# A change to a kernel

A Trainium2 kernel in Tile. Each change is traced through the code before it is run; then its result is given, and at the end why.

## The inputs

From the reference program:

~~~python
D_MODEL = 2048
BATCH = 1
SEQ = 256
DEPTH = 1
CHUNK = 64
Q_BLOCK = 128
EPS = 1e-6
ROPE_THETA = 10000.0
RET_HEADS = 8
RET_QK_DIM = 128
RET_V_DIM = 256
RET_QK_W = RET_HEADS * RET_QK_DIM
RET_V_W = RET_HEADS * RET_V_DIM
MLA_HEADS = 16
Q_LORA = 512
KV_LORA = 512
QK_NOPE = 128
QK_ROPE = 64
V_HEAD = 128
MLA_QK_DIM = QK_NOPE + QK_ROPE
MLA_V_W = MLA_HEADS * V_HEAD
D_FF = 4 * D_MODEL
IN_SPLITS = (RET_QK_W, RET_QK_W, RET_V_W, RET_V_W, Q_LORA, KV_LORA, QK_ROPE, D_MODEL, D_MODEL)
N_IN = sum(IN_SPLITS)
kernel_name = "hybrid_retention_mla_gated_encoder"
_drawn_inputs = setup_inputs
def setup_inputs(seed: int = 0) -> dict:
    key = jax.random.key(seed)
    ks = jax.random.split(key, 20)
    f32 = jnp.float32
    def nrm(k, shape, fan_in):
        return jax.random.normal(k, shape, f32) * (fan_in ** -0.5)
    def gain(k, shape):
        return 1.0 + 0.02 * jax.random.normal(k, shape, f32)
    x = jax.random.normal(ks[0], (BATCH, SEQ, D_MODEL), f32)
    start = jax.random.randint(ks[1], (BATCH, 1), 0, 4096, dtype=jnp.int32)
    positions = (start + jnp.arange(SEQ, dtype=jnp.int32)[None, :]).astype(jnp.int32)
    return {
        "x": x,
        "positions": positions,
        "norm_mix_g": gain(ks[2], (DEPTH, D_MODEL)),
        "w_in": nrm(ks[3], (DEPTH, D_MODEL, N_IN), D_MODEL),
        "ret_norm_g": gain(ks[4], (DEPTH, RET_V_W)),
        "w_ret_o": nrm(ks[5], (DEPTH, RET_V_W, D_MODEL), RET_V_W),
        "q_a_norm_g": gain(ks[6], (DEPTH, Q_LORA)),
        "w_q_b": nrm(ks[7], (DEPTH, Q_LORA, MLA_HEADS * MLA_QK_DIM), Q_LORA),
        "kv_a_norm_g": gain(ks[8], (DEPTH, KV_LORA)),
        "w_kv_b": nrm(ks[9], (DEPTH, KV_LORA, MLA_HEADS * (QK_NOPE + V_HEAD)), KV_LORA),
        "w_mla_o": nrm(ks[10], (DEPTH, MLA_V_W, D_MODEL), MLA_V_W),
        "w_out": nrm(ks[11], (DEPTH, D_MODEL, D_MODEL), D_MODEL),
        "norm_mlp_g": gain(ks[12], (DEPTH, D_MODEL)),
        "w_up": nrm(ks[13], (DEPTH, D_MODEL, D_FF), D_MODEL),
        "w_down": nrm(ks[14], (DEPTH, D_FF, D_MODEL), D_FF),
        "norm_f_g": gain(ks[15], (D_MODEL,)),
    }
def setup_inputs(seed=0):
    import zlib
    import numpy as np
    out = dict(_drawn_inputs(seed))
    spreads = {}
    factors = {'norm_mix_g': 3.887,
     'ret_norm_g': 22.912,
     'q_a_norm_g': 24.533,
     'kv_a_norm_g': 26.908,
     'norm_mlp_g': 12.366,
     'norm_f_g': 20.905}
    for name, (base, spread) in spreads.items():
        noise = np.random.default_rng([zlib.crc32(name.encode()), seed]).standard_normal(out[name].shape)
        drawn = base * np.exp(spread * noise) if base else spread * noise
        out[name] = __import__('jax').numpy.asarray(drawn.astype(out[name].dtype))
    for name, factor in factors.items():
        out[name] = (out[name] * factor).astype(out[name].dtype)
    return out
~~~

## The kernel

This version passes the check below. Parts that the changes do not touch are left out, as marked.

~~~python
import itertools
import math
from contextlib import ExitStack
import numpy as np
import concourse.bass as bass
import concourse.bacc as bacc
import concourse.tile as tile
from concourse import mybir
from concourse._compat import with_exitstack
from concourse.bass_utils import run_bass_kernel_spmd
F32 = mybir.dt.float32
F32R = mybir.dt.float32r
BF16 = mybir.dt.bfloat16
I32 = mybir.dt.int32
AF = mybir.ActivationFunctionType
ALU = mybir.AluOpType
P = 128
S = 256
D = 2048
KT = D // P
LORA = 512
LT = LORA // P
RH = 8
MH = 16
CHUNK = 64
DFF = 8192
FT = DFF // P
SU = 3
SJ = KT // 2
ST = SU * 1024 // P
EARLY, LATE = 6, 2
AHEAD = 4
PAIRED = 6
MAKE = 9, 2 * EARLY + 18
SUMS = (4, 7, 10), (0, 1, 2)
MANUAL = {getattr(mybir.EngineType, n) for n in ('Activation', 'DVE', 'PE', 'SP', 'Pool')}
SSF = 68
DP = FT // 2
KP = KT // 2
XC = 2, 10
EARLIES = 7, 15, 60
SEVEN = {"rg": ((2, 4, 5),), "rv": ((2, 4, 5), (2, 4, 5)), "gr": ((1, 3, 5, 6), (2, 4, 5)), "yr": ((2, 4, 5), (2, 4, 5)), "gm": ((3, 5, 6), (2, 4, 5))}
DS = (3, 6, 8, 11, 13, 16, 18, 20, 22, 24, 26), (3, 5, 7, 9, 11, 13, 15, 17, 19, 21, 23, 25, 27)
# ... lines 44 to 50 stand in the diff
EPS = 1e-6
QK_SCALE = float(192.0 ** -0.5)
LOWEST = -3.4e38
WARM = 8
MASKED = -3.0e38
MAGIC = 12582912.0
INV_2PI = float(np.float32(1.0 / (2.0 * math.pi)))
C1 = 6.25
C2 = 17.0 / 512.0
C3 = float(np.float32(2.0 * math.pi - C1 - C2))
PI_F = 3.1415925
V_MIX, V_RET, V_QA, V_KV, V_MLP, V_INV = 0, 16, 32, 36, 40, 56
N_VEC = 60
FIRSTS = 6
XN = (9, 13)
ANGLES = (0,) * 6 + (2,) * 8 + (0, 0)
FILL = 1, 1, 1, 1, 1, 1, 1, 1
LEAD = S + FIRSTS * P
C_ID, C_MASK = 0, 128
N_CONST = 512
def _consts():
    c = np.zeros((P, N_CONST), np.float32)
    c[:, C_ID : C_ID + P] = np.eye(P)
    p = np.arange(P)
    own = np.where(p[None, :] // CHUNK <= p[:, None] // CHUNK, 0.0, MASKED)
    c[:, C_MASK : C_MASK + 128] = own
    c[:, C_MASK + 256 : C_MASK + 384] = own
    return c
def _rope_cols():
    c = np.zeros((P, 4), np.float32)
    p = np.arange(P)
    inv64 = (10000.0 ** (-np.arange(64, dtype=np.float64) / 64)).astype(np.float32)
    inv32 = (10000.0 ** (-np.arange(32, dtype=np.float64) / 32)).astype(np.float32)
    c[:, 0] = np.tile(inv64, 2)
    c[:, 1] = np.tile(inv32, 4)
    c[:, 2] = np.where(p < 64, 1.0, -1.0)
    c[:, 3] = np.where(p % 64 < 32, 1.0, -1.0)
    return c
def _decay():
    lg = np.log(1.0 - 2.0 ** (-5.0 - np.arange(RH)))[None, :, None, None]
    m = np.arange(P)[:, None, None, None]
    n = np.arange(P)[None, None, None, :]
    diag = np.where(
        n // CHUNK < m // CHUNK, 0.0, np.exp(lg * np.abs(n - m))
    )
    diag = np.where(n // CHUNK > m // CHUNK, np.exp(lg * (n - m)), diag)
    off = np.exp(lg * (n + P - m))
    d = np.concatenate([diag, off], axis=2) * 128.0 ** -0.5
    return np.ascontiguousarray(d.reshape(P, RH, 256).astype(np.float32))
@with_exitstack
def block_kernel(ctx: ExitStack, tc: tile.TileContext, A):
    nc = tc.nc
    V, SC, G, PE = nc.vector, nc.scalar, nc.gpsimd, nc.tensor
    act = ctx.enter_context(tc.tile_pool(name="act", bufs=6))
    wp = ctx.enter_context(tc.tile_pool(name="wp", bufs=3))
    cp = ctx.enter_context(tc.tile_pool(name="cp", bufs=1))
    pmm = ctx.enter_context(tc.tile_pool(name="pmm", bufs=4, space=bass.MemoryType.PSUM))
    pat = ctx.enter_context(tc.tile_pool(name="pat", bufs=4, space=bass.MemoryType.PSUM))
    def big(name, dt=F32, shape=(P, KT, S)):
        return act.tile(list(shape), dt, tag="act16", name=name)
    class Pair:
        def __init__(self, name):
            self.t = [big(f"{name}{i}", F32R, (P, KT // 2, 2, S)) for i in range(2)]
        def both(self, k):
            return self.t[k // 8][:, k % 8].rearrange("p j n -> p (j n)")
        def hi(self, k, sl=slice(None)):
            return self.t[k // 8][:, k % 8, 0, sl]
        def lo(self, k, sl=slice(None)):
            return self.t[k // 8][:, k % 8, 1, sl]
        def span(self, k, n):
            b = self.t[k // 8][:, k % 8 : k % 8 + n]
            return b[:, :, 0], b[:, :, 1]
    class Lora:
        def __init__(self, t):
            self.t = t
        def both(self, k):
            return self.t[:, k].rearrange("p j n -> p (j n)")
        def hi(self, k, sl=slice(None)):
            return self.t[:, k, 0, sl]
        def lo(self, k, sl=slice(None)):
# ... lines 131 to 134 left out
        return pat.tile([P, 512], F32, tag="at", name=name)
# ... lines 136 to 138 left out
        dt, bufs = (F32, 5) if kind == "raw" else (F32R, 4)
        return wp.tile(shape, dt, tag=kind, bufs=bufs, name=f"{kind}{uid[0]}")
    def weights(src, shape, into=None):
        raw = wtile("raw", shape)
# ... lines 143 to 160 left out
    def t_unit(out, src, x):
        ws = [weights(src[:, half * HK : (half + 1) * HK], [P, HK, P]) for half in range(2)]
        for half, w in enumerate(ws):
            t_pass1(out, w, x, half * HK, HK, half == 0)
        for half, w in enumerate(ws):
# ... lines 166 to 175 left out
    def n_unit(outs, src, x, k0, nk, start, stop):
        for kh in range(0, nk, 2):
            w = weights(src[:, kh : kh + 2], [P, 2, 512])
            first, last = start and kh == 0, stop and kh == nk - 2
            for t, out in enumerate(outs):
                n_tile(out, w, x, t, k0 + kh, 2, first, last)
# ... lines 182 to 189 left out
    def combine(pair, j, o, pool=None):
        n = o.shape[1]
        if pool:
            x, q = (
                pool.tile([P, n, 2, 2, P], F32, tag=f"mix{i}", bufs=1, name=f"mix{i}{uid[0]}_{j}") for i in range(2)
# ... lines 195 to 197 left out
            x, q = wtile("raw", [P, n, 2, 2, P]), wtile("raw", [P, n, 4, P])
# ... lines 199 to 212 left out
    class Combos:
# ... lines 214 to 217 left out
        def make(self, c):
            if c % 2 == 0:
                self.t.append(big(f"{self.name}{c // 2}", F32R, (P, KT // 4, 2, 4, P)))
# ... lines 221 to 228 left out
    slot = [0]
    env = {}
    def rings(pool, more, sraw, forms, big=None):
        slot[0] = -1
# ... lines 233 to 246 left out
    class Step:
# ... lines 248 to 253 left out
            self.rb = wtile("raw", [P, 2, 512])
# ... lines 255 to 257 left out
                self.ra = wtile("raw", [P, 2, 512])
# ... lines 259 to 262 left out
        def prep(self, part):
            if part == 0:
                V.tensor_tensor(
                    out=self.fa, in0=self.rb[:, 1:].to_broadcast([P, 2, 512]), in1=self.ra, op=ALU.add
                )
                self.middle()
            r = (self.ra, self.fa, self.fb, self.rb[:, :1])[part]
            hi, lo = pair([P, r.shape[1], 512])
            split(hi, lo, r)
            self.ws[part] = hi, lo
            if part == 0:
                V.tensor_tensor(out=self.fb[:, 0], in0=self.fa[:, 0], in1=self.ra[:, 1], op=ALU.add)
                V.tensor_tensor(out=self.fb[:, 1], in0=self.fb[:, 0], in1=self.rb[:, 0], op=ALU.add)
        def middle(self):
            pass
        def mm(self, part):
# ... lines 279 to 283 left out
            first, last = self.j == 0, self.j == SJ - 1
            for f, i, o in PRODUCTS:
                if i == part:
                    ah, al = self.x.get(f, self.j)
                    q = self.qs[f]
                    PE.matmul(q, ah, hi[:, o], start=first, stop=False)
# ... lines 290 to 294 left out
    class Banks:
# ... lines 296 to 312 left out
    class Tokens:
        def __init__(self, pair, j, sets):
            self.pair, self.j, self.sets = pair, j, sets
# ... lines 316 to 318 left out
        mix = prep = cut = load
# ... lines 320 to 322 left out
        def get(self, f):
            if f in Combos.RAW:
                return self.block(*Combos.RAW[f])
            c = self.sets[self.j]
            return c[:, 0, Combos.FORM[f]], c[:, 1, Combos.FORM[f]]
    class Eight:
        def __init__(self, banks, src, h, into=None):
            self.banks, self.src, self.h, self.into, self.raw, self.ws = banks, src, h, into, {}, {}
        def load(self, part):
            if part == self.h.direct:
                self.h.load()
            self.raw[part] = wtile("raw", [P, 2, 512])
            nc.sync.dma_start(self.raw[part], self.src[:, 1:3] if part else self.src[:, 0::3])
        def prep(self, part):
            if part == 0:
                self.h.prep()
            if self.into:
                if part == 0:
                    self.over = big(f"over{uid[0]}", F32R, (P, 2, 2, 2, 512))
                hi, lo = self.over[:, part, 0], self.over[:, part, 1]
            else:
                hi, lo = pair([P, 2, 512])
            split(hi, lo, self.raw.pop(part))
            self.ws[part] = hi, lo
        def add(self, part, t, c):
            hi, lo = self.ws[part]
            i = c if part else 1 - c
            self.banks.add(ROLE[t, c], self.h.block(part, t), (hi[:, i], lo[:, i]))
        def mm(self, part):
            for t in range(2):
                for c in range(2):
                    self.add(part, t, c)
            self.ws.pop(part)
            self.after(part)
        def after(self, part):
            pass
    class Seven(Step):
        def __init__(self, banks, src, h, n, end=None):
            super().__init__(None, src, None, n, None, end)
            self.banks, self.h = banks, h
        def load(self, part):
            if part == 0:
                self.h.load()
            super().load(part)
        def prep(self, part):
            if part == 0:
                self.h.mix()
                self.h.prep()
            super().prep(part)
        def middle(self):
            self.h.cut()
# ... lines 374 to 385 left out
        banks.rest = {(0, 0): q5, (0, 1): e, (1, 0): f, (1, 1): t3}
# ... lines 387 to 394 left out
    later = []
    def soon(n):
        for entry in list(later):
            entry[0] -= 1
            if entry[0] < 0:
                later.remove(entry)
                entry[1]()
    def stream(parts, after):
        loaded = prepped = 0
        for n, (it, h) in enumerate(parts):
# ... lines 405 to 408 left out
            while prepped < min(len(parts), n + ahead + 1):
                parts[prepped][0].prep(parts[prepped][1])
# ... lines 411 to 414 left out
    def product(parts, name, src, x, sets, tmp, at, done, order):
        count = sum(isinstance(p, Seven) for p, h in parts if h == 0)
        for half in range(len(at)):
            banks = Banks(name, half, KP, len(at[half]))
            def end(banks=banks, half=half):
                sums = partial(banks, tmp)
                late = max(at[half]) > KP - 3
                later.extend([d if late else 2 * d + 1, lambda: next(sums)] for d in range(2))
            def last(part, banks=banks, half=half):
                if part:
                    for t in range(2):
                        for c in range(2):
                            later.append([2 * t + c, lambda t=t, c=c: done(banks, t, c, 2 * half + c)])
            s = list(range(len(sets)))[: len(at[half])]
            n = [j for j in order if j not in s]
            for m in range(KP):
                if m in at[half]:
                    j = s.pop(0)
                    st = Seven(banks, src[half, j], Tokens(x, j, sets), count, end if m == max(at[half]) else None)
                    parts += [(st, h) for h in range(4)]
                    count += 1
                else:
                    j = n.pop(0)
                    st = Eight(banks, src[half, j], Tokens(x, j, sets))
# ... lines 439 to 508 left out
    firsts = [(mmps if j < 4 else atps)(f"first{j}") for j in range(FIRSTS)]
# ... lines 510 to 512 left out
    def angles():
        V.tensor_copy(posf, posi)
        yield
        for j, (ang, kk) in enumerate(turned):
# ... lines 517 to 530 left out
    with tc.manual_schedule(engines=MANUAL):
        rows, turning = [], angles()
        def fetch(k):
            t = lead0[:, N_VEC:] if k == 0 else wtile("raw", [P, LEAD])
            d = N_VEC + k * LEAD
            cuts = {0: (-N_VEC, S, S + 3 * P, LEAD), 1: (0, S + 3 * P, LEAD)}.get(k, (0, LEAD))
            for c0, c1 in zip(cuts, cuts[1:]):
                o = N_VEC if k == 0 else 0
                nc.sync.dma_start((lead0 if k == 0 else t)[:, o + c0 : o + c1], A["lead"][:, d + c0 : d + c1])
            rows.append(t)
# ... lines 541 to 546 left out
        for k in range(KT):
            if k > 1:
                fetch(k)
            if k == 4:
                nc.sync.dma_start(posi, A["positions"].partition_broadcast(P))
            elif k == 10:
                nc.sync.dma_start(con, A["con"])
            if k in XN:
                r = XN.index(k)
                nc.sync.dma_start(xn[:, r], A["x"][r * P : (r + 1) * P])
# ... lines 557 to 572 left out
            for _ in range(ANGLES[k]):
                next(turning, None)
# ... lines 575 to 593 left out
    def table(j):
# ... lines 595 to 605 left out
        tabs.append((cos, sin))
# ... lines 607 to 623 left out
    class Turned:
        def __init__(self, u):
            self.u, self.raw, self.ws = u, {}, {}
        def load(self, part):
            self.raw[part] = wtile("raw", [P, HK, P])
            nc.sync.dma_start(self.raw[part], A["w_rqk"][self.u][:, part * HK : (part + 1) * HK])
        def prep(self, part):
            hi, lo = pair([P, HK, P])
            split(hi, lo, self.raw.pop(part))
            self.ws[part] = hi, lo
        def mm(self, part):
# ... lines 635 to 639 left out
            if part:
# ... lines 641 to 644 left out
                if i:
                    later.append([1, lambda: rope(qk[:, :, h], vals.pop(h), *tabs[0], 64)])
    vals = {}
    rv = big("rv", shape=(P, 2, D))
    def tokens(out, act):
        def done(banks, t, c, col):
            o = out[:, t, col * 512 : (col + 1) * 512]
            V.tensor_tensor(out=o, in0=banks.q[ROLE[t, c]], in1=banks.rest[t, c], op=ALU.add)
            later.append([1, lambda: SC.activation(o, o, act, scale=rx[:, t : t + 1])])
        return done
    def run(parts, after=lambda n: None):
        with tc.manual_schedule(engines=MANUAL):
            stream(parts, after)
            while later:
                soon(0)
    def room(name, more, sraw, big=None):
        ctx = ExitStack()
        pool = ctx.enter_context(tc.tile_pool(name=name, bufs=1))
        tmp = pool.tile([P, 4, 512], F32, name=f"{name}sums")
# ... lines 664 to 666 left out
    sums = big("sumsa", shape=(P, 8, 512))
    tmp = sums[:, :4]
    rings(None, 2, False, sums[:, 4:].rearrange("p (a b) n -> p a b n", a=2), spare)
    xs = [xc[:, i] for i in range(3)]
    parts = [(t, h) for t in map(Turned, range(FIRSTS, 2 * RH)) for h in range(2)]
    product(parts, "rv", A["w_rv"], x, xs, tmp, SEVEN["rv"], tokens(rv, AF.Copy), range(KP))
# ... lines 673 to 675 left out
    def gates(banks, t, c, col):
# ... lines 677 to 680 left out
        later.append([1, lambda: SC.activation(o, o, AF.Silu, scale=rx[:, t : t + 1])])
    product(parts, "rg", A["w_rg_s"], x, xs, tmp, SEVEN["rg"], gates, range(KP))
    making = iter([])
    def after(n):
# ... lines 685 to 692 left out
        next(making, None)
# ... lines 694 to 698 left out
    def n_cols(name, src, x, c, between=()):
        pss = [mmps(f"{name}{c}{t}") for t in range(2)]
        todo = iter(between)
        for kq in range(4):
            n_unit(pss, src[4 * c + kq], x, 4 * kq, 4, kq == 0, kq == 3)
            fn = next(todo, None)
# ... lines 705 to 708 left out
    def lora_norm(s, parts):
# ... lines 710 to 715 left out
        for i, (t, c0, ps) in enumerate(parts):
# ... lines 717 to 745 left out
    def compress():
        for t in range(2):
            pkv.append([mmps(f"kv{t}"), mmps(f"kw{t}")])
        for k in range(0, KT, 2):
            for half in range(2):
                w = weights(A["w_ckv"][k // 2, half], [P, 2, 288])
# ... lines 752 to 761 left out
    def queries():
        pcq.extend(atps(f"cq{t}") for t in range(2))
        for k in range(0, KT, 2):
            w = weights(A["w_cq"][k // 2], [P, 2, 512])
# ... lines 766 to 770 left out
            else:
                next(making, None)
# ... lines 773 to 782 left out
    if True:
        preps, sds, ons = {}, {}, {}
        def ret_gates():
            for g in range(2, RH // 2):
                pss = [mmps(f"rg{g}{t}") for t in range(2)]
                for kq in range(4):
                    for kh in range(2):
                        src = A["w_rg"][4 * g - 8 + kq][:, 2 * kh : 2 * kh + 2]
# ... lines 791 to 797 left out
        def ret_prep(h):
# ... lines 799 to 806 left out
            nc.sync.dma_start(dec, A["dec"][:, h])
# ... lines 808 to 829 left out
            on = rp.tile([P, 2, S], F32, tag="on", bufs=3, name=f"on{h}")
# ... lines 831 to 860 left out
        for h in range(RH):
            next(gates, None)
# ... lines 863 to 867 left out
            for _ in range(FILL[h]):
                next(gates, None)
            ret_values(h)
        next(kvs)
        next(kvs)
        ret_out(RH - 2)
        next(kvs)
        next(kvs)
# ... lines 876 to 878 left out
    for _ in range(4):
        next(kvs)
# ... lines 881 to 894 left out
    xs.append(xd[:, 0])
    parts = product([], "gr", A["w_gret"], x, xs, tmp, SEVEN["gr"], tokens(m1, AF.Sigmoid), range(KP))
    def after(n):
# ... lines 898 to 904 left out
        if n >= gm_at + 1:
            next(turning, None)
    product(parts, "yr", A["w_ret_o"], ry, [yc[:, i] for i in range(yc.shape[1])], tmp, SEVEN["yr"], gated, range(KP))
    gm_at = len(parts)
    gm = cc = None
    product(
        parts, "gm", A["w_gmla"], x, xs, tmp, SEVEN["gm"], lambda *a: tokens(gm, AF.Sigmoid)(*a), range(KP)
# ... lines 912 to 917 left out
    with ExitStack() as mctx:
# ... lines 919 to 927 left out
        for j, b in enumerate(sides):
# ... lines 929 to 931 left out
        for j, b in enumerate(sides):
# ... lines 933 to 936 left out
        def mla_scores(h):
# ... lines 938 to 949 left out
            for j, sl in enumerate(parts):
# ... lines 951 to 954 left out
            for j, sl in enumerate(parts):
# ... lines 956 to 960 left out
            for j, sl in enumerate(parts):
# ... lines 962 to 987 left out
        def mla_projections(g):
            j0 = 2 * (g % 2)
            raw = rope_pool.tile([P, 2, S], F32, tag="val", bufs=2, name=f"raw{g}")
            for i, ps in lora_pair(A["w_qpe"][g // 2, :, j0 : j0 + 2], cq, g == 0):
                join(raw[:, i], ps)
                if i:
# ... lines 994 to 996 left out
                    for j, b in enumerate(sides):
# ... lines 998 to 1007 left out
            for jj in range(2):
                js = slice(2 * jj, 2 * jj + 2)
                qh = []
                for i, ps in lora_pair(A["w_qn"][g, :, js], cq, g == jj == 0):
# ... lines 1012 to 1016 left out
                    qh.append((q0[:, :P], qs))
                    yield
                for i, ps in lora_pair(A["w_kn"][g, :, js], ckv, g == jj == 0):
# ... lines 1020 to 1027 left out
            for kh in range(2):
                n_unit(pss, A["w_v"][g, :, 2 * kh : 2 * kh + 2], ckv, 2 * kh, 2, kh == 0, kh == 1)
# ... lines 1030 to 1036 left out
        mob = [Banks("mo", half, KP, n) for half, n in enumerate((0, 4))]
        def mla_out_begin():
            rings(None, 0, False, None)
            todo = itertools.chain(*(combine(my, 2 * i, msets[:, 2 * i : 2 * i + 2]) for i in range(2)))
            for j in range(6):
                d = Eight(mob[0], A["w_mla_o"][0, j], Tokens(my, j, None))
                for part in range(2):
                    d.load(part)
                    d.prep(part)
                    d.mm(part)
                    if 2 * j + part >= MADE:
                        next(todo, None)
# ... lines 1049 to 1055 left out
        def mla_attention(g):
            plan = {}
            slots = SLOTS[g == 3]
            for fn, when in zip((mla_scores, mla_turn, mla_values), slots):
                for i in range(4):
                    plan.setdefault(when[i], []).append((fn, 4 * g + i))
# ... lines 1062 to 1065 left out
        def interleave(a, b):
            for _ in a:
                next(b, None)
# ... lines 1069 to 1084 left out
    def mlp_turn(c, jj, d, ps=atps):
        kt = 4 * c + 2 * jj
        pT = transposed(f"ht{c}{jj}", hn, kt, ps)
        def cut():
            for j in range(2):
                g = vec[:, V_MLP + kt + j : V_MLP + kt + j + 1]
                split(hT.hi(kt + j), hT.lo(kt + j), pT[:, j * S : (j + 1) * S], scale=g)
        later.append([d, cut])
    def merge_turn(c, jj, ps):
        kt = 4 * c + 2 * jj
        pT = transposed(f"mt{c}{jj}", gm, kt, ps)
        later.append([1, lambda: split(*mg.span(kt, 2), pT.rearrange("p (j n) -> p j n", j=2))])
# ... lines 1097 to 1107 left out
    def at(n, fn):
        plan.setdefault(n, []).append(fn)
# ... lines 1110 to 1121 left out
    def summed(c, t, ps):
        h = entry(c, t)
        V.tensor_tensor(out=h, in0=ps, in1=h, op=ALU.add)
        later.append([0, lambda: SC.activation(ps, h, AF.Square, accum_out=ssh[:, t, c : c + 1])])
    class Chunk:
        def __init__(self, c, m, outs):
            self.c, self.m, self.outs = c, m, outs
        def load(self, part):
            self.raw = wtile("raw", [P, 2, 512])
            k = self.m % 2 * 2
            nc.sync.dma_start(self.raw, A["w_out"][4 * self.c + self.m // 2][:, k : k + 2])
        def prep(self, part):
            self.w = pair([P, 2, 512])
            split(*self.w, self.raw)
        def mm(self, part):
            c, m, outs = self.c, self.m, self.outs
            if m == 0:
                outs.extend(atps(f"wo{c}{t}") for t in range(2))
            for t in range(2):
                n_tile(outs[t], self.w, mg, t, 2 * m, 2, m == 0, m == 7)
            if m == 7:
                later.extend([t * (c == 0), lambda t=t: summed(c, t, outs[t])] for t in range(2))
    def over(banks):
        def fn(part):
            if part:
                for i, (t, c) in enumerate(((0, 0), (1, 0), (0, 1), (1, 1))):
                    later.append([i, lambda t=t, c=c: merged(banks, t, c)])
        return fn
    def in_pairs(banks, src, x, seq, used, then, over):
        count, steps = sum(k == 7 for k, _ in seq), 0
        for k, j in seq:
            h = Tokens(x, j, used)
            if k == 7:
                steps += 1
                def end():
                    sums = partial(banks, wsums)
                    later.extend([d, lambda: next(sums)] for d in range(2))
                    then()
                it = Seven(banks, src[j], h, steps - 1, end if steps == count else None)
                parts.extend((it, part) for part in range(4))
            else:
                it = Eight(banks, src[j], h)
                parts.extend((it, part) for part in range(2))
        if over:
            it.after = over
    def mo_half(half, seq):
        used = [msets[:, i] for i in range(4)]
        in_pairs(mob[half], A["w_mla_o"][half], my, seq, used, lambda: None, over(mob[half]))
# ... lines 1170 to 1175 left out
    def chunks(c):
        outs = []
        parts.extend((Chunk(c, m, outs), 0) for m in range(8))
# ... lines 1179 to 1182 left out
    def raised():
# ... lines 1184 to 1187 left out
        later.extend([2 + t, lambda t=t: fn(t)] for t in range(2))
    def ended(part):
        if part:
            for i, (c, t) in enumerate(((0, 0), (0, 1), (1, 0), (1, 1))):
                later.append([i, lambda t=t, c=c: summed(2 + c, t, wob.q[ROLE[t, c]])])
    seq = [(7 if j in FINAL else 8, j) for j in FORDER]
    used = {j: wsets[:, i] for i, j in enumerate(FINAL)}
    def final(seq, then):
        return in_pairs(wob, A["w_out_s"], mg, seq, used, raised, then)
# ... lines 1197 to 1200 left out
    at(base + 1, lambda: nc.sync.dma_start(hn, A["x"].rearrange("(t p) d -> p t d", p=P)))
    for i in range(4):
        at(base + 3 + i, lambda i=i: merge_turn(2 + i // 2, i % 2, atps))
    at(base + FSETS, lambda: makings.append(combine(mg, FINAL[0], wsets[:, :2])))
    for jj in range(2):
        at(mid + 9, lambda jj=jj: mlp_turn(0, jj, jj + 1))
    at(base + MAKE0, lambda: makings.append(hc.make(0)))
# ... lines 1208 to 1213 left out
    at(off + 2, lambda: makings.append(hc.make(1)))
# ... lines 1215 to 1220 left out
    hid = [
        hidd.tile([P, 2, S], F32, name=f"hid{i}") if i in WHOLE else hidd.tile([P, 2, 2, S], F32, name=f"hid{i}")
# ... lines 1223 to 1225 left out
    def store(pair, t):
        if pair in WHOLE:
# ... lines 1228 to 1234 left out
        later.append([1, rest])
# ... lines 1236 to 1243 left out
    class Unit:
        def __init__(self, i, order, between=None):
            self.i, self.order, self.between, self.raw, self.ws = i, order, between, {}, {}
        def load(self, part):
            self.raw[part] = wtile("raw", [P, HK, P])
            k = (part ^ self.order) * HK
            nc.sync.dma_start(self.raw[part], A["w_up"][self.i][:, k : k + HK])
        def prep(self, part):
            hi, lo = pair([P, HK, P])
            split(hi, lo, self.raw.pop(part))
            self.ws[part] = hi, lo
# ... lines 1255 to 1265 left out
        def evict(self):
# ... lines 1267 to 1272 left out
            V.tensor_tensor(out=u[:, n], in0=t[:, 0], in1=t[:, 1], op=ALU.add)
            def rest():
                for f in (AF.Relu, AF.Square):
                    SC.activation(u[:, n : n + 1], u[:, n : n + 1], f)
                if n:
                    store(pair, open_pairs.pop(pair))
            later.append([2, rest])
    turns = []
    def turn(u, jj):
        pT = atps(f"zt{u}{jj}")
        for j in range(2):
            kt = 2 * jj + j
            for t in range(2):
                o = j * S + t * P
                src = zo[:, 0, 2 * t + kt // 4, kt % 4 * P : kt % 4 * P + P]
                PE.transpose(pT[:, o : o + P], src, ident)
        square(4 * u + jj, pT)
    def step(u, j, qs):
        def end():
            sums = s_end(qs, zo[:, 0].rearrange("p (t c) n -> p t c n", t=2), zo[:, 1])
            next(sums)
            later.extend([d, lambda: next(sums)] for d in SUMS[u == SU - 1])
            turns.extend(lambda jj=jj: turn(u, jj) for jj in range(4))
        def between():
            if turns and j:
                turns.pop(0)()
        return Step(qs, A["w_up_s"][u, j], hc, j, between, end)
    def drain(n):
        def fn(part):
            for _ in range(n[part]):
                turns.pop(0)()
        return fn
    early = [Unit(i, 1) for i in range(EARLY)]
    parts += [(e, h) for h in range(2) for e in early]
    units = list(range(EARLY, FT - ST - LATE))
    slots = [(u, j, h) for u in range(SU) for j in range(SJ) for h in (1, 3)][:-1]
    whole = [t for t in slots if t[2] == 3]
    room = len(units) - len(whole)
    halves = [t for t in slots if t[2] == 1]
    if room >= 0:
        use = set(whole) | {halves[i * len(halves) // room] for i in range(room)}
    else:
        use = {t for t in whole if t[1] != PAIRED or t[0] >= -room}
    for u in range(SU):
        qs = {}
        for j in range(SJ):
            st = step(u, j, qs)
            for h in range(4):
                parts.append((st, h))
                if (u, j, h) in use:
                    un = Unit(units.pop(0), 0)
                    parts += [(un, 0), (un, 1)]
    assert not units
    for n, i in enumerate(range(FT - ST - LATE, FT - ST)):
        un = Unit(i, 0, drain(((0, 1), (1, 2))[n]))
        parts += [(un, 0), (un, 1)]
    down = len(parts)
    combs, sets = {}, {}
    ssf = cp.tile([P, 2, SSF], F32, name="ssf")
    rf = cp.tile([P, 2], F32, name="rf")
    class Hidden:
        def __init__(self, j):
            self.j = j
            self.direct = j not in WHOLE
        def load(self):
            if self.direct:
                self.t = hp.tile([P, 2, 2, S], F32R, tag="dd", bufs=5, name=f"dd{uid[0]}")
                nc.sync.dma_start(self.t.bitcast(F32), hid[self.j])
            else:
                self.raw = held(f"hl{uid[0]}")
                nc.sync.dma_start(self.raw, hid[self.j])
        def prep(self):
            if not self.direct:
                self.t = hp.tile([P, 2, 2, S], F32R, tag="ds", bufs=2, name=f"ds{uid[0]}")
                split(self.t[:, 0], self.t[:, 1], self.raw)
        def mix(self):
            self.q = None
            if self.j not in sets:
                if self.direct:
                    self.raw = held(f"hl{uid[0]}")
# ... lines 1353 to 1360 stand in the diff
                r = self.raw.rearrange("p k (t n) -> p (k t) n", t=2)
                V.tensor_tensor(
                    out=q[:, :2], in0=r[:, :1].to_broadcast([P, 2, P]), in1=r[:, 1:3], op=ALU.subtract
                )
                V.tensor_tensor(out=q[:, 2], in0=q[:, 1], in1=r[:, 1], op=ALU.subtract)
                V.tensor_tensor(out=q[:, 3], in0=q[:, 2], in1=r[:, 3], op=ALU.add)
        def cut(self):
            if self.q is not None:
                split(sets[self.j][:, 0], sets[self.j][:, 1], self.q)
        def block(self, k, t):
            ts = slice(t * P, (t + 1) * P)
            return self.t[:, 0, k, ts], self.t[:, 1, k, ts]
        def get(self, f):
            if f in Combos.RAW:
                return self.block(*Combos.RAW[f])
# ... lines 1376 to 1381 stand in the diff
        def narrow(self, t, c):
            last = mmps("dnlast")
            for q, cs in ((self.banks.q[ROLE[t, c]], slice(0, 256)), (last, slice(256, 512))):
                own = q is last
                for part, (hi, lo) in self.ws.items():
                    i = c if part else 1 - c
                    ah, al = self.h.block(part, t)
                    q = q[:, :256]
                    PE.matmul(q, ah, hi[:, i, cs], start=own and part == 0, stop=False)
                    PE.matmul(q, ah, lo[:, i, cs], start=False, stop=False)
                    PE.matmul(q, al, hi[:, i, cs], start=False, stop=part == 1)
            return last
    def residual(half, t, c):
        o = (2 * half + c) * 512
        return hn2[:, t, o : o + 512]
    def fold(half, t, c, p):
        h = residual(half, t, c)
        V.scalar_tensor_tensor(h, in0=p, scalar=rh2[:, t : t + 1], in1=h, op0=ALU.mult, op1=ALU.add)
    def finish(half, t, c, n, lo=0, hi=512):
        h = residual(half, t, c)[:, lo:hi]
        ps = both[half].q[ROLE[t, c]][:, lo:hi]
        V.scalar_tensor_tensor(h, in0=ps, scalar=rh2[:, t : t + 1], in1=h, op0=ALU.mult, op1=ALU.add)
        def square():
            o = gt[:, 1, c * 512 + lo : c * 512 + hi] if half else ps
            SC.activation(o, h, AF.Square, accum_out=ssf[:, t, n : n + 1])
        return square
    def scale(t, c):
        h = residual(0, t, c)
        V.tensor_tensor(out=h, in0=h, in1=gt[:, 0, c * 512 : (c + 1) * 512], op=ALU.mult)
    def placed(seven, at):
        s, n = list(seven), [j for j in (*range(ST // 2, DP), *range(ST // 2)) if j not in seven]
        return [(s if m in at else n).pop(0) for m in range(DP)]
    def sums(t, n):
        r = rf[:, t : t + 1]
        if n == 2:
            V.reduce_sum(r, ssf[:, t, :3], axis=mybir.AxisListType.X)
            V.tensor_scalar(r, r, 1.0 / D, EPS, op0=ALU.mult, op1=ALU.add)
            return
        V.scalar_tensor_tensor(r, in0=ssf[:, t, n : n + 1], scalar=1.0 / D, in1=r, op0=ALU.mult, op1=ALU.add)
        if n == 4:
            G.tensor_tensor(out=r, in0=r, in1=negh[:, :1], op=ALU.pow)
    def normalize(t, lo, hi, eng=nc.sync):
        r = rf[:, t : t + 1]
        o = hn2[:, t, lo:hi]
        if lo < 1024:
            SC.activation(o, o, AF.Copy, scale=r)
        else:
# ... lines 1429 to 1439 stand in the diff
        def end(banks=banks):
            sums = partial(banks, gt[:, 1].rearrange("p (i n) -> p i n", i=4))
# ... lines 1442 to 1449 stand in the diff
            elif half and m == 1:
                hooks[len(parts)] = len(FETCH)
            if m in at:
                st = Seven(banks, A["w_down"][half, j], Hidden(j), count, end if m == max(at) else None)
                parts += [(st, h) for h in range(4)]
                count += 1
            elif half and m >= DP - KEPT:
# ... lines 1457 to 1463 stand in the diff
        for fn in plan.pop(n, ()):
            fn()
        if makings and (n < off + 2 * EARLY or n % 2 == 0):
            if next(makings[0], makings) is makings:
                makings.pop(0)
        if n == off - 1:
            wctx.close()
            zd = zctx.enter_context(tc.tile_pool(name="zd", bufs=1))
            env["forms"] = big("forms", shape=(P, 4, 2, 512))
        if n == down - 8:
            zctx.close()
            hp = ctx.enter_context(tc.tile_pool(name="hp", bufs=1))
        if n == off + 3:
            keep = hidd.tile([P, 2, D], F32, name="hnkeep")
            SC.dma_start(keep, hn)
            zo = big("zo", shape=(P, 2, 4, 512))
        elif n - off in MAKE:
            makings.append(hc.make(2 + MAKE.index(n - off)))
        at = hooks.get(n, -1)
        if at == 0:
            hn2 = big("hn2", shape=(P, 2, D))
            gt = big("gt", shape=(P, 2, D))
        if 0 <= at < 4:
            t, part = at % 2, slice(at // 2 * 1024, at // 2 * 1024 + 1024)
            nc.sync.dma_start(hn2[:, t, part], keep[:, t, part])
        elif at == 4:
            nc.sync.dma_start(gt[:, 0], A["norm_f_g"].partition_broadcast(P))
        elif at == len(FETCH):
            for t in range(2):
                for c in range(2):
                    def one(t=t, c=c):
                        later.append([1, finish(0, t, c, c)])
                    later.append([2 * t + c, one])
                    later.append([6 + 2 * t + c, lambda t=t, c=c: scale(t, c)])
    zo = keep = hn2 = gt = hp = zd = None
    rings(zp, MORE, True, wforms)
    with tc.manual_schedule(engines=MANUAL):
        stream(parts, after)
        assert not later
        for t in range(2):
            for c in range(2):
                for d in kept:
                    if (t, c) == (1, 1) and d is kept[-1]:
                        tail = d.narrow(t, c)
                        continue
                    for part in range(2):
                        d.add(part, t, c)
                if c == 0:
                    finish(1, t, 0, 2)()
                    if t:
                        for i in range(2):
                            normalize(0, 512 * i + 1024, 512 * i + 1536)
                            normalize(0, 512 * i, 512 * i + 512)
                    sums(t, 2)
                else:
                    square = finish(1, t, 1, 3, 0, 256)
                    square()
                    square = finish(1, t, 1, 4, 256, 512)
                    if t:
                        h = residual(1, 1, 1)[:, 256:]
                        V.scalar_tensor_tensor(
                            h, in0=tail[:, :256], scalar=rh2[:, 1:], in1=h, op0=ALU.mult, op1=ALU.add
                        )
                    square()
                    sums(t, 3)
                    sums(t, 4)
        for lo, hi in ((1024, 1280), (0, 256), (1280, 2048), (256, 1024)):
            normalize(1, lo, hi, SC if lo < 1024 else nc.sync)
def _t_units(w):
    k, n = w.shape
    return np.ascontiguousarray(w.reshape(k // P, P, n // P, P).transpose(2, 1, 0, 3))
def _n_units(w):
    k, n = w.shape
    u = w.reshape(k // 512, 4, P, n // 512, 512).transpose(3, 0, 2, 1, 4)
    return np.ascontiguousarray(u.reshape(-1, P, 4, 512))
def _s_steps(w):
    k, n = w.shape
    b = w.reshape(k // 256, 2, P, n // 1024, 2, 512)
    q = np.stack([b[:, 0, :, :, 1], b[:, 1, :, :, 0], b[:, 1, :, :, 1], b[:, 0, :, :, 0]], axis=3)
    return np.ascontiguousarray(q.transpose(2, 0, 1, 3, 4))
def _cols(v):
    return np.asarray(v).reshape(-1, P).T
def kernel(x, positions, norm_mix_g, w_in, ret_norm_g, w_ret_o, q_a_norm_g, w_q_b,
           kv_a_norm_g, w_kv_b, w_mla_o, w_out, norm_mlp_g, w_up, w_down, norm_f_g):
# ... lines 1548 to 1560 left out
    ins = {
# ... lines 1562 to 1586 left out
        "w_down": _s_steps(np.asarray(w_down)[0]),
# ... lines 1588 to 1590 left out
    A = {
        n: nc.dram_tensor(n, a.shape, mybir.dt.from_np(a.dtype), kind="ExternalInput").ap()
        for n, a in ins.items()
    }
    A["out"] = nc.dram_tensor("out", (S, D), F32, kind="ExternalOutput").ap()
    with tile.TileContext(nc, schedule_with_timeline_sim=True) as tc:
        block_kernel(tc, A)
    res = run_bass_kernel_spmd(nc, [ins], core_ids=[0])
    return np.asarray(res.results[0]["out"]).reshape(1, S, D)
~~~

## The check

Each version is built for the chip and then run in the instruction-level simulator with its race detector on. The run must end, and the outputs must be finite and agree with the reference within bounds. A version can fail by a data race, a semaphore race, a deadlock, NaN or inf, wrong values, a read of memory that it has not written, or a refusal by the build. The simulator fills memory that was never written with NaN and refuses most reads of bytes that still belong to an earlier tile. Tile gives a tile its slot at its first write; tiles of one tag take their slots in the order in which the code first writes them, while other ready work may be reordered; a deadlock over slots is found when the kernel is built.

## Change 1, to the kernel above

~~~diff
--- before.py
+++ after.py
@@ -44,7 +44,8 @@
 MADE, MERGE, MORDER = 5, 1, ((8, 4), (8, 5), (7, 0), (8, 6), (7, 1), (7, 2), (7, 3), (8, 7))
 FINAL, FORDER, FSETS, HEAD, MAKE0 = (4, 5), (0, 1, 2, 3, 6, 4, 5, 7), 8, 3, 35
 WHOLE = (14, 17, 20, 23, 26, 30, 31, 8, 9, 10, 11)
-EVERY = 3
+BORDER = (29, 30)
+ENDS = ((1, 5), (3, 7)), ((1, 5), (3, 7))
 FETCH = 3, 6, 10, 13, 16
 KEPT = 3
 MORE = 3
@@ -1353,8 +1354,8 @@
                     V.tensor_tensor(
                         out=self.raw, in0=self.t[:, 0].bitcast(F32), in1=self.t[:, 1].bitcast(F32), op=ALU.add
                     )
-                n = len(sets) % len(WHOLE)
-                if len(sets) < len(WHOLE) and n % 4 == 0:
+                n = len(sets)
+                if n % 4 == 0:
                     combs[n // 4] = big(f"comb{n // 4}", F32R, (P, 4, 2, 4, P))
                 sets[self.j] = combs[n // 4][:, n % 4]
                 self.q = q = held(f"dq{uid[0]}").rearrange("p k (t n) -> p (k t) n", t=2)
@@ -1376,6 +1377,13 @@
             i = {5: 0, 2: 1, 6: 2, 4: 3}[f]
             c = sets[self.j]
             return c[:, 0, i], c[:, 1, i]
+    class Sets(Eight):
+        def prep(self, part):
+            super().prep(part)
+            if part == 0:
+                self.h.mix()
+            else:
+                self.h.cut()
     class Kept(Eight):
         def mm(self, part):
             pass
@@ -1429,11 +1437,9 @@
             V.scalar_tensor_tensor(o, in0=o, scalar=r, in1=gt[:, 0, lo:hi], op0=ALU.mult, op1=ALU.mult)
         eng.dma_start(A["out"][t * P : (t + 1) * P, lo:hi], o)
     both = [Banks("dn", half, DP, len(at)) for half, at in enumerate(DS)]
-    extra = [j for j in range(DP) if j not in WHOLE][: len(DS[1]) - len(WHOLE)]
-    again = list(WHOLE)
-    for i, j in enumerate(extra):
-        again.insert(EVERY * (i + 1) - 1, j)
-    orders = placed(WHOLE, DS[0]), placed(again, DS[1])
+    first = placed(WHOLE, DS[0])
+    extra = [first[m] for m in BORDER]
+    orders = first, placed([*WHOLE, *extra], DS[1])
     hooks, kept, count = {}, [], 0
     for half, banks in enumerate(both):
         at = DS[half]
@@ -1442,8 +1448,9 @@
             def spread(t):
                 for c in range(2):
                     fold(banks.half, t, c, banks.rest[t, c])
-            later.extend([2 * d + 1, lambda: next(sums)] for d in range(2))
-            later.extend([2 * d + 5, lambda d=d: spread(d)] for d in range(2))
+            for (n, m), d in zip(ENDS[banks.half], range(2)):
+                later.append([n, lambda: next(sums)])
+                later.append([m, lambda d=d: spread(d)])
         for m, j in enumerate(orders[half]):
             if half == 0 and m in FETCH:
                 hooks[len(parts)] = FETCH.index(m)
@@ -1457,7 +1464,7 @@
                 kept.append(Kept(banks, A["w_down"][half, j], Hidden(j), m != DP - 2))
                 parts += [(kept[-1], h) for h in range(2)]
             else:
-                d = Eight(banks, A["w_down"][half, j], Hidden(j))
+                d = (Eight if half or m not in BORDER else Sets)(banks, A["w_down"][half, j], Hidden(j))
                 parts += [(d, h) for h in range(2)]
     def after(n):
         nonlocal zo, keep, hn2, gt, hp, zd
~~~

### Trace

**Step 1. The hunks.**
- Constants: `EVERY` goes; `BORDER = (29, 30)` and `ENDS` come.
- `Hidden.mix`: `n` becomes `len(sets)` with no modulus and no bound, so `big(f"comb{n // 4}", ...)` (pool `act`, tag `act16`) can be called for any `n` divisible by 4.
- New class `Sets(Eight)`: calls `h.mix()` at prep part 0 and `h.cut()` at part 1; it touches `held` tiles, `sets` and `combs`.
- Orders: `first`, `extra` from `BORDER`, and the second order with the extras last.
- `end` of the down product: delays read from `ENDS`.
- Half 0 builds `Sets` at m = 29 and 30 in place of `Eight`.

**Step 2. The orders.** `DP` = 64 // 2 = 32 and `ST // 2` = 24 // 2 = 12. `DS[0]` has 11 entries, as has `WHOLE`. In `placed` for half 0, `n` is 12, 13, 15, 16, 18, 19, 21, 22, 24, 25, 27, 28, 29, then 0 to 7: 21 entries for 32 − 11 = 21 places. Trip m = 0 takes 12; m = 3 takes 14 from `s`; m = 26 takes 11, the last of `s`; m = 29, 30, 31 take 5, 6, 7. So `extra` = [5, 6].

Half 1: `DS[1]` has 13 entries and the list is the 11 of `WHOLE` plus 5, 6. The remaining 19 fill 19 places, with m = 29, 30, 31 taking 3, 4, 7 as `Kept`. Neither list runs out, and every j occurs once per half.

**Step 3. The delays.** Could `ENDS` move a read of a sum ahead of its write? For both halves `zip(ENDS[...], range(2))` gives (1, 5) with d = 0 and (3, 7) with d = 1. The old code gave 2d+1 = 1, 3 and 2d+5 = 5, 7. The delays match. Only the list order differs, and no two of the four entries share a delay. `lambda d=d: spread(d)` binds its own d, and the other lambda only advances `sums`. Nothing changes here.

**Step 4. `Sets` and its inputs.** Does `mix` have `self.t` at prep part 0? Entries 5 and 6 are not in `WHOLE`, so `direct` is true, and `Eight.load` calls `h.load()` at `part == self.h.direct`, which is part 1. Prep of part 0 must therefore follow load of part 1 in `stream`. The lines setting the two look-aheads are left out (405 to 408), so that order cannot be closed on the page. When it holds, `self.t` is a DMA-filled tile, `self.raw = held(...)` is written by the add of hi and lo, and `q` is formed from `r`. All four rows of `q` are written: `q[:, :2]`, then `q[:, 2]`, then `q[:, 3]`. The DVE adds run on SBUF operands.

**Step 5. `cut` and later reads.** `cut` runs at prep part 1 with `self.q` set, and writes both `sets[j][:, 0]` and `sets[j][:, 1]`. Half 1 meets j = 5 at m = 25 and j = 6 at m = 27, as `Seven` with a fresh `Hidden`. There `self.j in sets`, `q` is None and `cut` does nothing. The bytes read are those the half-0 `Sets` wrote, under the same dictionary key. By data flow the change is sound.

**Step 6. Which comb tile each set takes.** The `len(sets)` values in program order are:
- n = 0 to 3 (j = 14, 17, 20, 23): `comb0`;
- n = 4 to 7 (26, 30, 31, 8): `comb1`;
- n = 8 to 10 (9, 10, 11): `comb2[:, 0..2]`;
- n = 11 (j = 5, m = 29): `comb2[:, 3]`;
- n = 12 (j = 6, m = 30): 12 % 4 = 0, hence a new `comb3`.

The old code took n modulo 11: its twelfth and thirteenth sets reused `comb0[:, 0]` and `comb0[:, 1]`, and the guard `len(sets) < len(WHOLE)` kept it from allocating another tile. So the new version has one more `act16` tile.

**Step 7. Are there six slots for them?** `act` is opened with `bufs=6`, and `big` always uses tag `act16`. One comb tile takes 4·2·4·128·4 = 16384 bytes per partition, a whole slot of KT·S·4 = 16384. Tiles live when `comb3` is first written, at half 0, m = 30:
- `hn2`: first written by the hook at m = 3, read by `normalize` at the end.
- `gt`: written by the hook at m = 16, read by `normalize` and used as square output at the end.
- `comb0`, `comb1`, `comb2`: all have readers in half 1, since the half-1 order starts with all of `WHOLE`.
- `forms`: `env["forms"] = big("forms", shape=(P, 4, 2, 512))`, 16384 bytes, made at `n == off - 1`.

That is six without `comb3`. Earlier occupants such as `zo` and the `hc` tiles do not help: the slots are full with these six alone.

**Step 8. Is `forms` still live?** This is the doubtful member. `Seven` extends `Step`, and `Seven.prep` calls `super().prep(part)`, which at part 0 writes `self.fa` and `self.fb` and later splits them. The assignment of `fa` and `fb` stands in omitted lines. The printed evidence is that `env["forms"]` has four `[2, 512]` entries, matching `fa` and `fb` for two steps, that it replaces `wforms` right after `wctx.close()`, and that nothing printed later replaces it before the down product. Half 1 has thirteen `Seven` steps up to m = 27, so on this reading `forms` is written and read well after half 0's m = 30.

**Step 9. What `comb3` waits for.** Its first write is the `split` in `cut`, at prep part 1 of the m = 30 entry. Tile allots the slot at that write, so it must wait for one of the six to be released:
- `comb0` is released only after its half-1 readers, the last being j = 23 at m = 9;
- `comb1` and `comb2` go later still;
- `forms` after m = 27;
- `hn2` and `gt` at the very end.

All of those accesses need half-1 weights, which are split after this prep on the same engines. The stream is under `manual_schedule(engines=MANUAL)` with Activation, DVE, PE, SP and Pool, so the code's order stands. The write waits for readers that stand behind it: a cycle over slots, with no schedule that escapes.

**Step 10. Other places.** `held` gains two uses of `hl` and `dq` of the kind `Seven` already makes; its buffer count is not shown. PSUM use in `Sets.mm` is `Eight.mm` unchanged, so the banks and start flags do not move.

**Step 11. Weighing.** The orders, delays and set contents check out. The seventh `act16` tile against six slots is met while the kernel is built, before any value is computed. The remaining doubt is whether `forms` truly stays in use in the down product; if it did not, its slot would serve `comb3`. The look-ahead of Step 4 is a smaller doubt. The forecast is a deadlock over slots.

Verdict before the run: it deadlocks (chance of passing: 14 in 100).

### Result

The version deadlocked.

~~~text
DeadlockException: Deadlock detected!
Tile comb3_12951 (needed by I-12978, InstTensorCopy from kernel.py::473) is waiting for a slot of tag 'act16' of pool 'act' (bufs=6); all of that tag's slots are held by comb0_11704, comb1_12177, comb2_12590, forms_8267, gt_11801, hn2_11800.
Tile raw1344_13054 (needed by I-13055, InstDMACopy from kernel.py::336) is waiting for a slot of tag 'raw' of pool 'wp' (bufs=5); all of that tag's slots are held by raw1331_12943, raw1334_12972, raw1337_12992, raw1340_13014, raw1343_13032.
If the tiles on a line above must be live at the same time, raise bufs= for their tag or give some of them another tag.
  line 1603, in kernel: with tile.TileContext(nc, schedule_with_timeline_sim=True) as tc:
~~~

## Trying a fix

Steps 6 to 9 found this: `comb3`, the thirteenth set's tile, waits on six `act16` slots held by `comb0` to `comb2`, `forms`, `gt` and `hn2`. Repair: build that set in half 1, over a set already spent; the twelfth stays at the border.

~~~diff
--- before.py
+++ after.py
@@ -1355,5 +1355,5 @@
                         out=self.raw, in0=self.t[:, 0].bitcast(F32), in1=self.t[:, 1].bitcast(F32), op=ALU.add
                     )
-                n = len(sets)
+                n = len(sets) if len(sets) < 12 else 9
                 if n % 4 == 0:
                     combs[n // 4] = big(f"comb{n // 4}", F32R, (P, 4, 2, 4, P))
@@ -1465,5 +1465,5 @@
                 parts += [(kept[-1], h) for h in range(2)]
             else:
-                d = (Eight if half or m not in BORDER else Sets)(banks, A["w_down"][half, j], Hidden(j))
+                d = (Eight if half or m != BORDER[0] else Sets)(banks, A["w_down"][half, j], Hidden(j))
                 parts += [(d, h) for h in range(2)]
     def after(n):
~~~

Entry 5 fills `comb2[:, 3]`; entry 6 is built by its own `Seven` at m = 27 into `comb2[:, 1]`, whose entry 10 was last used at m = 21, fourteen parts earlier. No `comb3` remains. `comb0` and `comb1` are free before the two `over` tiles at m = 29 and 31. The remaining risk is the left-out look-ahead and the `held` and `dd` rings with direct entries late in half 1; it looks small. Chance of passing: 85 in 100.

The patched version passed the check.

The build passes, so the slot wait is gone, and the simulator's values agree; nothing was run on a chip. The patch cures the fault. It gives up part of the change: entry 6 is mixed in half 1, no longer at the border of the halves. The literals 12 and 9 hold only for these orders. The fourteen parts between m = 21 and m = 27 are counted correctly.

## Why change 1 failed

A tile gets its slot at its first write, by the check's text, and gives it up only after every access to it, as Tile generates releases. Under `manual_schedule` the last accesses to all six holders stand behind the first write of `comb3`, so no slot frees. Before the change, `len(sets) % len(WHOLE)` with its guard `len(sets) < len(WHOLE)` opened no tile after the eleventh set.

On a chip. The build stops while the instructions are being ordered, so no program exists and nothing reaches a chip.

The trace in hindsight. Steps 6, 7 and 9 decided it, and their set indices, tile size and m values hold when recounted. Step 10 is false where it says that "`held` gains two uses": thirteen sets are mixed before and after the change, and the two extras, formerly j = 0 and 1 in half 1, only moved to half 0. Step 8 rested on inference, since the lines assigning `fa` and `fb` are left out; the message settles it by listing `forms` among the holders. Step 4's load order was also left out; the patched version still uses `Sets` at m = 29 and passes, so that order holds there. No second fault showed.

To carry over. When a change adds a tile to a tag, here by dropping a modulus and a guard, count the tiles of that tag live at the new tile's first write. If they fill `bufs`, check whether all accesses to one of them can finish without waiting for that write.
